# A change to a kernel

A Trainium2 kernel in raw Bass for eight cores. Each change is traced through the code before it is run; then its result is given, and at the end why.

## The inputs

From the reference program:

~~~python
D_MODEL = 1024
BATCH = 1
SEQ = 1024
DEPTH = 1
CHUNK = 64
RMS_EPS = 1e-6
LN_EPS = 1e-5
D_FF = 2816
DN_HEADS = 8
DN_DK = 128
DN_DV = 128
DN_CONV = 4
DN_QK = DN_HEADS * DN_DK
DN_V = DN_HEADS * DN_DV
GM_GROUPS = 8
GM_WIDTH = 1024
GM_CH = GM_WIDTH // GM_GROUPS
GM_CHUNK = 128
D_IN = 2 * DN_QK + 2 * DN_V + 2 * DN_HEADS + 2 * GM_WIDTH + 2 * D_MODEL
kernel_name = "hybrid_deltanet_gmlp_macaron"
_drawn_inputs = setup_inputs
def setup_inputs(seed: int = 0) -> dict:
    key = jax.random.key(seed)
    ks = iter(jax.random.split(key, 32))
    f32 = jnp.float32
    def dense(shape, fan_in):
        return jax.random.normal(next(ks), shape, f32) * (fan_in ** -0.5)
    def gain(shape):
        return 1.0 + 0.05 * jax.random.normal(next(ks), shape, f32)
    L = DEPTH
    x = jax.random.normal(next(ks), (BATCH, SEQ, D_MODEL), f32)
    ffn1_norm_w = gain((L, D_MODEL))
    ffn1_w_gate = dense((L, D_MODEL, D_FF), D_MODEL)
    ffn1_w_up = dense((L, D_MODEL, D_FF), D_MODEL)
    ffn1_w_down = dense((L, D_FF, D_MODEL), D_FF)
    mix_norm_w = gain((L, D_MODEL))
    w_in = dense((L, D_MODEL, D_IN), D_MODEL)
    dn_conv_w = dense((L, DN_CONV, 2 * DN_QK + DN_V), DN_CONV)
    dn_a_log = jnp.log(jax.random.uniform(next(ks), (L, DN_HEADS), f32, 1.0, 16.0))
    dt = jnp.exp(jax.random.uniform(next(ks), (L, DN_HEADS), f32, np.log(1e-3), np.log(1e-1)))
    dn_dt_bias = dt + jnp.log(-jnp.expm1(-dt))
    dn_out_norm_w = gain((L, DN_DV))
    dn_w_o = dense((L, DN_V, D_MODEL), DN_V)
    sgu_norm_w = gain((L, GM_WIDTH))
    sgu_norm_b = 0.02 * jax.random.normal(next(ks), (L, GM_WIDTH), f32)
    sgu_w_s = 0.5 * dense((L, GM_GROUPS, GM_CHUNK, GM_CHUNK), GM_CHUNK)
    sgu_b = gain((L, GM_GROUPS, GM_CHUNK))
    gmlp_w_o = dense((L, GM_WIDTH, D_MODEL), GM_WIDTH)
    w_out = dense((L, D_MODEL, D_MODEL), D_MODEL)
    ffn2_norm_w = gain((L, D_MODEL))
    ffn2_w_gate = dense((L, D_MODEL, D_FF), D_MODEL)
    ffn2_w_up = dense((L, D_MODEL, D_FF), D_MODEL)
    ffn2_w_down = dense((L, D_FF, D_MODEL), D_FF)
    final_norm_w = gain((D_MODEL,))
    return {"x": x, "ffn1_norm_w": ffn1_norm_w, "ffn1_w_gate": ffn1_w_gate, "ffn1_w_up": ffn1_w_up,
            "ffn1_w_down": ffn1_w_down, "mix_norm_w": mix_norm_w, "w_in": w_in, "dn_conv_w": dn_conv_w,
            "dn_a_log": dn_a_log, "dn_dt_bias": dn_dt_bias, "dn_out_norm_w": dn_out_norm_w,
            "dn_w_o": dn_w_o, "sgu_norm_w": sgu_norm_w, "sgu_norm_b": sgu_norm_b, "sgu_w_s": sgu_w_s,
            "sgu_b": sgu_b, "gmlp_w_o": gmlp_w_o, "w_out": w_out, "ffn2_norm_w": ffn2_norm_w,
            "ffn2_w_gate": ffn2_w_gate, "ffn2_w_up": ffn2_w_up, "ffn2_w_down": ffn2_w_down,
            "final_norm_w": final_norm_w}
def setup_inputs(seed=0):
    import zlib
    import numpy as np
    out = dict(_drawn_inputs(seed))
    spreads = {}
    factors = {'dn_out_norm_w': 3.534,
     'sgu_norm_w': 8.0,
     'sgu_norm_b': 32.94,
     'sgu_b': 3.664,
     'ffn2_norm_w': 3.222}
    for name, (base, spread) in spreads.items():
        noise = np.random.default_rng([zlib.crc32(name.encode()), seed]).standard_normal(out[name].shape)
        drawn = base * np.exp(spread * noise) if base else spread * noise
        out[name] = __import__('jax').numpy.asarray(drawn.astype(out[name].dtype))
    for name, factor in factors.items():
        out[name] = (out[name] * factor).astype(out[name].dtype)
    return out
~~~

## The kernel

This version passes the check below. Parts that the changes do not touch are left out, as marked.

~~~python
import concourse.bass as bass
import numpy as np
from concourse import mybir
from contextlib import ExitStack
P = 128
CORES = 8
SEQ = 1024
OWN = SEQ // CORES
HALVES = 2
HALF = SEQ // HALVES
D = 1024
DT = D // P
# ... lines 13 to 15 left out
HEADS = 8
TAPS = 4
C = 128
NCH = HALF // C
HG = 4
AB = 64
LANE_A = 32
B32 = 32
BLK = 512
NB = D // BLK
# ... lines 26 to 29 left out
LATE = 3
# ... lines 31 to 34 left out
V_N1, V_NM, V_N2, V_DT, V_AL, V_SBIAS, V_CW = 0, 8, 16, 24, 25, 26, 34
# ... lines 36 to 45 left out
        self.units, self.kts, self.at = [], [], {}
# ... lines 47 to 51 left out
        self.at[kind, p, i, g] = x
# ... lines 53 to 67 left out
        for kind, after in (("abT", 1), ("cum", 2)) + ((("xs", 1), ("xd", 3)) if p == 0 else ()):
# ... lines 69 to 96 left out
def spread_over(pieces, chunks, stages, chunk_weights):
# ... lines 98 to 100 left out
    scale = sum(map(cost, pieces)) / sum(weights)
# ... lines 102 to 109 left out
def build(nc, x, vec, cst, w_gate1, w_up1, w_down1, w_q, w_k, w_v, w_ba, w_mix, w_yb, w_ya, w_out, w_gu2, w_dn2,
# ... lines 111 to 120 left out
    with ctx:
        KB = 1024
        here = [(nc.sbuf_base + 63) // 64 * 64]
        def region(size):
            at = here[0]
            here[0] += (size + 31) // 32 * 32
            return at
        def tile(name, shape, dt, at):
            return nc.alloc_sbuf_tensor_at(name, shape, dt, offset=at)
        def new(name, shape, dt=f32):
            return tile(name, shape, dt, region(int(np.prod(shape[1:])) * 4))
        XH_AT, XL_AT, HH_AT, HL_AT, H_AT, K_AT, V_AT = (region(16 * KB) for _ in range(7))
        half = [P, DT, HALF]
        xh, xl = tile("xh", half, f32r, XH_AT), tile("xl", half, f32r, XL_AT)
        hh, hl = tile("hh", half, f32r, HH_AT), tile("hl", half, f32r, HL_AT)
        h = tile("h", half, f32, H_AT)
        kf, vf = tile("kf", half, f32, K_AT), tile("vf", half, f32, V_AT)
# ... lines 138 to 146 stand in the diff
        e_at = [DN_AT + 4 * KB]
        def tail_tile(name, dt):
            e_at[0] += 4 * KB
            assert e_at[0] <= DN_AT + DN_SIZE
            return tile(name, [P, DT * P], dt, e_at[0] - 4 * KB)
# ... lines 152 to 163 left out
            b = raw_of[n][0]
            seen[b] = seen.get(b, 0) + 1
            raw_fills.append(seen[b])
        GATE_AT = here[0]
# ... lines 168 to 174 stand in the diff
        st, bnst, consts, a_rate = new("st", [P, 16]), new("bnst", [P, 16]), new("consts", [P, 8]), new("a_rate", [P, 8])
        assert here[0] <= nc.sbuf_usable_end, (here[0], nc.sbuf_usable_end)
        def over(name, key, shape):
            return tile(name, shape, f32, DN_AT + dn_offset[key])
        dn_offset, o_ = {}, 0
        for key, t in dn.items():
            dn_offset[key] = o_
            o_ += int(np.prod(t.shape[1:])) * 4
        ab_z, ab_y, ab_t = (over(n, (k, 0), [P, HALF]) for n, k in (("ab_z", "X"), ("ab_y", "D"), ("ab_t", "AT")))
# ... lines 184 to 186 left out
        qf = tile("qf", [P, HEADS, OWN], f32, HH_AT)
        gv, gu, go = (tile(n, own, f32, HH_AT + 4 * KB * (j + 1)) for j, n in enumerate(("gv", "gu", "go")))
# ... lines 189 to 203 left out
        aux = [ctx.enter_context(nc.psum_tensor(f"aux{s}", [P, HALF], f32)) for s in range(4)]
        bank = {(g, n): aux[2 * g + n][:, :].rearrange("p (h i) -> p h i", h=HG) for g in range(2) for n in range(2)}
        bankc = {(g, n): aux[2 * g + n][:, 0:HG * B32].rearrange("p (h i) -> p h i", h=HG) for g in range(2) for n in range(2)}
        bank64 = {(g, n): aux[2 * g + n][:, 0:HG * 2 * B32].rearrange("p (h i) -> p h i", h=HG)
                  for g in range(2) for n in range(2)}
        bankt = {g: aux[2 * g][:, HALF // 2:HALF // 2 + HG * B32].rearrange("p (h i) -> p h i", h=HG) for g in range(2)}
        quad = [slice(B32 * b, B32 * b + B32) for b in range(P // B32)]
        def sem(name):
            return ctx.enter_context(nc.semaphore(name))
        w_loaded = [sem(f"w_loaded{s}") for s in range(RAW_RING_E)]
# ... lines 214 to 220 stand in the diff
        cv = {n: sem(f"conv_{n}") for n in ("in", "step", "done", "silu")}
# ... lines 222 to 229 stand in the diff
        tl = {n: sem(f"tail_{n}") for n in (
            "o_sq", "o_var", "o_root", "o_inv", "o_n", "on", "oT", "oh", "ol", "ya", "m", "mT", "mh", "ml", "h2", "n2_sq",
            "n2_var", "n2_root", "n2_inv", "h2T", "x2h", "x2l", "silu", "hid", "hidT", "hh", "hl", "h3", "nf_sq", "nf_var",
            "nf_sum", "nf_root", "nf_inv", "out")}
# ... lines 234 to 268 left out
        L2_Q = 2 * HEADS
        def dv(c, g):
            return 2 * c + g + 1
        def bc_mid(t, n):
            return t.unsqueeze(1).to_broadcast([P, n, t.shape[-1]])
        def bc_row(t, w):
            return t.unsqueeze(2).to_broadcast([P, t.shape[-1], w])
# ... lines 276 to 281 stand in the diff
            return slice((c % NCH) * C, (c % NCH) * C + C)
        LAST = 2 * NCH - 1
        lane = slice(LANE_A, LANE_A + HEADS)
        def l2_batch(p, b):
            return [(p * HEADS + hd, hd) for hd in range(HG * b, HG * b + HG)]
# ... lines 287 to 327 left out
        def _(sp):
            sp.dma_start(vecs[:, :], vec).then_inc(vec_in, 16)
# ... lines 330 to 387 left out
        def _(act):
            A = nc.scalar.activation
            done = [0]
            def splits(through):
                while done[0] <= min(through, len(plan.kts) - 1):
# ... lines 393 to 397 left out
                    A(his[b][:, 0:w], raws[r][:, 0:w], ACT.Copy).then_inc(w_hi_done, 1)
# ... lines 399 to 401 left out
            def square(i, k):
                if k:
                    act.wait_ge(nm["added"], DT * i + k)
                A(sq[:, :], h[:, k, :], ACT.Square).then_inc(nm["sq"], 1)
            def root(i, source, ready=None):
                act.wait_ge(*(ready or (nm["sums"], (i + 1) // 2 + 1)))
                A(col[i][:, 0:NCH], source[:, 0:NCH], ACT.Sqrt, bias=consts[:, 0:1], scale=1.0 / D).then_inc(nm["root"], 1)
            def broadcast(i, source, ready=None):
                act.wait_ge(*(ready or (nm["bc"], (i + 1) // 2 + 1)))
                A(rstd[i % 2][:, :], source[:, :], ACT.Copy).then_inc(nm["rstd"], 1)
            def ffn_piece(u):
# ... lines 413 to 416 left out
                elif u.kind == "up":
                    act.wait_ge(ff["prod"], ffi(u) + 1)
                    A(hh[:, u.i - sum(FF_GROUPS[:u.g]), :], up_s[:, :], ACT.Copy).then_inc(ff["hi"], 1)
                elif u.g == len(FF_GROUPS) - 1:
                    i = 2 * u.p + 1
                    act.wait_ge(ff["down"], dni(u) + 1)
                    A(xh[:, u.i, :], h[:, u.i, :], ACT.Copy, scale=vecs[:, V_NM + u.i:V_NM + u.i + 1]).then_inc(nm["hi"], 1)
                    square(i, u.i)
            def l2_inverse(batch):
                for e, j in batch:
                    act.wait_ge(l2["sum"], e + 1)
                    A(aux[j % HG][:, :], aux[j % HG][:, :], ACT.Ln, bias=consts[:, 2:3]).then_inc(l2["ln"], 1)
                for e, j in batch:
                    act.wait_ge(l2["ln"], e + 1)
                    A(aux[j % HG][:, :], aux[j % HG][:, :], ACT.Exp, scale=-0.5).then_inc(l2["inv"], 1)
            def l2_square(e, t, w):
                act.wait_ge(cv["silu"], conv_index[w] + 1)
                if e >= 2:
                    act.wait_ge(l2["sum"], e - 1)
                A((gate_s, up_s)[e % 2][:, :], t, ACT.Square).then_inc(l2["sq"], 1)
# ... lines 437 to 449 stand in the diff
                    a = acc[u.u % NACC]
                    if at == ("k", 1):
                        root(2 * p + 1, aux[0])
                    if u.kind == "ab":
                        broadcast(2 * p + 1, aux[0])
# ... lines 455 to 458 left out
                    if u.kind == "cum":
                        act.wait_ge(ab["gv"], 2 * p + 2)
                        A(eg[:, :], a[:, 0:NCH * HEADS], ACT.Exp).then_inc(ab["gact"], 1)
                        A(gl[:, :], a[:, NCH * HEADS:2 * NCH * HEADS], ACT.Exp).then_inc(ab["gact"], 1)
                        A(kd[:, :], kd[:, :], ACT.Exp).then_inc(ab["gact"], 1)
# ... lines 464 to 468 left out
                    if p == 0 and at == ("v", HEADS - 1):
                        act.wait_ge(acc_done, u.u + 1)
                        for k in range(DT):
                            act.wait_ge(x_in[1][k // (DT // 2)], 16)
                            A(xh[:, k, :], h[:, k, :], ACT.Copy, scale=vecs[:, V_N1 + k:V_N1 + k + 1]).then_inc(nm["hi"], 1)
# ... lines 474 to 483 left out
                    if at == ("k", 3):
                        beta_decay(p)
                    if at == ("k", 5):
                        l2_inverse(l2_batch(p, 0))
# ... lines 488 to 502 stand in the diff
                            last = A(dn["Xc", g][quad[b], :, :], bankc[g, 1][quad[b], :, :], ACT.Copy)
                        last.then_inc(ds["X5"], 1)
                    elif s == "u5":
                        act.wait_ge(ds["T"], (c * 5 + 4) * 2 + g + 1)
                        for b, q in enumerate(quad):
                            A(dn["TT", g][q, :, q], dn["TTc", g][q, :, :], ACT.Copy)
                        for b in range(2):
                            A(dn["Tf", g][quad[b], :, quad[b]], dn["Tc", g][quad[b], :, :], ACT.Copy)
                        act.wait_ge(ds["u5"], dv(c, g))
                        A(dn["TT", g][quad[0], :, quad[1]], bankc[g, 0][quad[0], :, :], ACT.Copy, scale=-1.0)
# ... lines 513 to 520 stand in the diff
                        A(dn["X6", g][64:128, :, :], bank64[g, 1][64:128, :, :], ACT.Copy).then_inc(ds["X6"], 1)
# ... lines 522 to 527 stand in the diff
                    if s < len(u.slots) - 1:
                        return
                rc = col[3][:, NCH - 1:NCH]
                o = slice(BLK * u.i, BLK * u.i + BLK)
                if u.kind in PROJ:
                    act.wait_ge(acc_done, u.u + 1)
                    dst = {"gv": gv, "gu": gu, "go": go, "ga": ga, "gb": gb}[u.kind]
                    f = {"gv": ACT.Gelu, "gu": ACT.Gelu, "go": ACT.Silu}.get(u.kind, ACT.Sigmoid)
                    A(dst[:, o], acc[u.u % NACC][:, :], f, scale=rc).then_inc(pr["act"], 1)
# ... lines 537 to 539 left out
                elif u.kind == "q" and u.i % HG == HG - 1:
# ... lines 541 to 545 left out
                    A((up_s, total)[b][:, :], t, ACT.Square).then_inc(l2["sq"], 1)
                elif u.kind == "qs" and u.i == NB - 1:
                    for b in range(NB):
                        t = acc[U["qs", 0, b, 0].u % NACC]
                        act.wait_ge(acc_done, U["qs", 0, b, 0].u + 1)
                        A(t[:, :], t[:, :], ACT.Ln, bias=consts[:, 2:3]).then_inc(l2["ln"], 1)
                    for b in range(NB):
                        t = acc[U["qs", 0, b, 0].u % NACC]
                        act.wait_ge(l2["ln"], L2_Q + b + 1)
                        A(t[:, :], t[:, :], ACT.Exp, scale=-0.5, bias=consts[:, 3:4]).then_inc(l2["inv"], 1)
                elif u.kind == "hT":
                    act.wait_ge(acc_done, u.u + 1)
                    A(ht[:, o], acc[u.u % NACC][:, :], ACT.Copy).then_inc(pr["hT"], 1)
# ... lines 559 to 562 left out
                if u.kind == "gu" and u.i == 0:
                    act.wait_ge(pr["var"], 1)
                    A(st[:, 2:3], st[:, 1:2], ACT.Sqrt, bias=consts[:, 1:2]).then_inc(pr["root"], 1)
            act.wait_ge(setup, 6)
            act.wait_ge(vec_in, 16)
            for k in range(DT):
                act.wait_ge(x_in[0][k], 16)
                A(xh[:, k, :], h[:, k, :], ACT.Copy, scale=vecs[:, V_N1 + k:V_N1 + k + 1]).then_inc(nm["hi"], 1)
# ... lines 571 to 595 left out
            for g in range(2):
                act.wait_ge(tl["o_var"], g + 1)
                A(st[:, 4 + HG * g:4 + HG * g + HG], st[:, 4 + HG * g:4 + HG * g + HG], ACT.Sqrt, bias=consts[:, 0:1],
                  scale=1.0 / P).then_inc(tl["o_root"], 1)
# ... lines 600 to 607 left out
            def tail_piece(u, s):
# ... lines 609 to 615 left out
                if (u, s) in h2_flips:
                    g = h2_flips[u, s]
                    act.wait_ge(tl["h2T"], g + 1)
                    for k in range(HG * g, HG * g + HG):
                        A(x2h[:, k, :], bank[g, 0][:, k % HG, :], ACT.Copy,
                          scale=vecs[:, V_N2 + k:V_N2 + k + 1]).then_inc(tl["x2h"], 1)
# ... lines 622 to 648 left out
        def _(dve):
            TT, TS, STT = nc.vector.tensor_tensor, nc.vector.tensor_scalar, nc.vector.scalar_tensor_tensor
            mult, add, sub = ALU.mult, ALU.add, ALU.subtract
# ... lines 652 to 663 left out
            def low(i, k, vcol):
                dve.wait_ge(nm["hi"], DT * i + k + 1)
                STT(xl[:, k, :], h[:, k, :], vecs[:, vcol + k:vcol + k + 1], xh[:, k, :].bitcast(f32), mult, sub)\
                    .then_inc(nm["ready"], 1)
# ... lines 668 to 688 left out
            def ffn_piece(u):
# ... lines 690 to 706 left out
                else:
# ... lines 708 to 711 left out
                    STT(h[:, u.i, :], a[:, :], 0.5, h[:, u.i, :], mult, add).then_inc(ff["down"], 1)
# ... lines 713 to 722 left out
            def conv(u):
# ... lines 724 to 726 left out
                dst = {"k": kf, "v": vf, "q": qf}[u.kind][:, u.i, :]
# ... lines 728 to 730 left out
                if u.p == 0 and conv_index[u]:
                    dve.wait_ge(pad, 2 + conv_index[u])
                src = conv_late if u in late else conv_in
                if u.kind == "q":
                    TT(src[:, 0:n + TAPS - 1], a[:, first:], rstd[1][:, first:], mult).then_inc(cv["in"], 1)
                else:
                    if u.p:
                        nc.vector.tensor_copy(src[:, 0:TAPS - 1], halo[:, row - HEADS, 0:TAPS - 1]).then_inc(pad, 1)
                    TT(src[:, TAPS - 1:TAPS - 1 + n], a[:, :], rstd[1][:, :], mult).then_inc(cv["in"], 1)
                    if u.p:
                        dve.wait_ge(pad, 2 + 2 * HEADS + row - HEADS + 1)
                dve.wait_ge(cv["in"], conv_index[u] + 1)
                tap = V_CW + row * TAPS
                step(TS(dst, src[:, TAPS - 1:TAPS - 1 + n], vecs[:, tap + TAPS - 1:tap + TAPS], None, mult))
                for j in range(TAPS - 2, -1, -1):
                    ins = STT(dst, src[:, j:j + n], vecs[:, tap + j:tap + j + 1], dst, mult, add)
                    if j:
                        step(ins)
                ins.then_inc(cv["done"], 1)
                if u.p == 0:
                    nc.vector.tensor_copy(halo[:, row - HEADS, 0:TAPS - 1], conv_in[:, n:n + TAPS - 1]).then_inc(pad, 1)
            def l2_scale(batch, t):
# ... lines 753 to 761 stand in the diff
                    nc.vector.memset(la[:, :], 0.0).then_inc(pad, 1)
                    dve.wait_ge(pad, 2)
                for u in kv[p]:
                    at = u.kind, u.i
                    a = acc[u.u % NACC]
                    if at == ("k", 1):
                        inverse(2 * p + 1)
                    if u.kind == "xs":
                        inverse(2)
# ... lines 771 to 791 stand in the diff
                            TT(ab_z[0:AB, :], acc[w.u % NACC][0:AB, :], rstd[1][0:AB, :], mult).then_inc(ab["z"], 1)
                        elif w in conv_index:
                            conv(w)
                    if u.slots:
# ... lines 796 to 806 stand in the diff
                    if at == ("v", 6 if p == 0 else HEADS - LATE - 1):
                        l2_scale(l2_batch(p, 1), lambda j: kf[:, j, :])
            def block_mask(n, part=slice(0, P)):
                return blocks[part, n, :].unsqueeze(1).to_broadcast([part.stop - part.start, HG, B32])
            def flat(t):
# ... lines 812 to 827 stand in the diff
                        dve.wait_ge(cv["done"], conv_index[U["v", c // NCH, last_v, 0]] + 1)
                        if c == 0:
                            dve.wait_ge(pad, 2 + 2 * HEADS)
                    for g, B in both:
                        dve.wait_ge(ds["tk"], dv(c, g))
                        TT(B("Ktm"), bank[g, 0], cols(kd, g, c), mult).then_inc(ds["Kd"], 1)
                elif s == "kk":
# ... lines 835 to 853 stand in the diff
                            last = TT(dn["TTc", g][q, :, :], dn["NT", g][q, :, q], block_mask(1, q), mult)
                        last.then_inc(ds["L0"], 1)
                    for g, B in both:
                        dve.wait_ge(ds["L0"], dv(c, g))
                        TT(B("TTc"), block_mask(0), B("TTc"), sub).then_inc(ds["TT"], 1)
                    for g, B in both:
                        dve.wait_ge(ds["TT"], c * 10 + g + 1)
                        nc.vector.transpose(flat(dn["Tc", g]), flat(dn["TTc", g])).then_inc(ds["T"], 1)
                elif s == "KS":
# ... lines 863 to 868 stand in the diff
                        dve.wait_ge(ds["V"], dv(c, g))
                        TT(B("V"), B("V"), B("X"), sub).then_inc(ds["Rr"], 1)
                elif s[:2] == "xp":
                    l = int(s[2])
                    for g, B in both:
                        dve.wait_ge(ds["xp"], (c * 4 + l - 1) * 2 + g + 1)
                        TT(B("Xc"), bankc[g, 1], block_mask(1 + l), mult).then_inc(ds["X"], 1)
                elif s[:2] == "up":
                    l = int(s[2])
                    for g, B in both:
                        dve.wait_ge(ds["up"], (c * 4 + l - 1) * 2 + g + 1)
                        dve.wait_ge(ds["T"], (c * 5 + l - 1) * 2 + g + 1)
                        TT(B("TTc"), B("TTc"), bankc[g, 0], sub).then_inc(ds["TT"], 1)
# ... lines 882 to 901 stand in the diff
                if s is not None:
                    ahead(u.slots[s])
                    if s < len(u.slots) - 1:
                        return
                o = slice(BLK * u.i, BLK * u.i + BLK)
                a = acc[u.u % NACC]
                a_h = a[:, :].rearrange("p (h i) -> p h i", h=HG)
                if u.kind == "qs" and u.i == NB - 1:
                    for b in range(NB):
                        t = qf[:, heads(b), :].rearrange("p h i -> p (h i)")
                        dve.wait_ge(l2["inv"], L2_Q + b + 1)
                        TT(t, t, acc[U["qs", 0, b, 0].u % NACC][:, :], mult).then_inc(l2["used"], 1)
                if u.kind == "gu" and u.i == 0:
                    for b in range(NB):
                        dve.wait_ge(pr["act"], b + 1)
                        nc.vector.bn_stats(bnst[:, 6 * b:6 * b + 6], gv[:, BLK * b:BLK * b + BLK]).then_inc(pr["bn"], 1)
                    dve.wait_ge(pr["bn"], NB)
                    nc.vector.bn_aggr(st[:, 0:2], bnst[:, 0:12]).then_inc(pr["var"], 1)
                if u.kind == "gu" and u.i == 1:
# ... lines 921 to 924 left out
                    TS(z[:, :], gv[:, :], st[:, 0:1], st[:, 3:4], sub, mult).then_inc(pr["z"], 1)
                    dve.wait_ge(pr["z"], 1)
                    dve.wait_ge(rows_in, 48)
                    TT(z[:, :], z[:, :], sw[:, :], mult).then_inc(pr["zw"], 1)
                    dve.wait_ge(pr["zw"], 1)
                    TT(z[:, :], z[:, :], sb[:, :], add).then_inc(pr["zs"], 1)
                    nc.vector.memset(w_st[:, :].rearrange("p (m t) -> p m t", m=HEADS)[GM_CHUNK_BLOCK:P, :, 0:GM_CHUNK_BLOCK],
                                     0.0).then_inc(pr["w_st"], 1)
                if u.kind == "go":
                    dve.wait_ge(pr["act"], PROJ.index("go") * NB + u.i + 1)
                    t = go[:, o].rearrange("p (h i) -> p h i", h=HG)
                    TT(t, t, bc_mid(dn_w[:, :], HG), mult).then_inc(pr["gd"], 1)
                if u.kind == "mix":
                    dve.wait_ge(acc_done, u.u + 1)
                    t = z[:, o].rearrange("p (h i) -> p h i", h=HG)
                    TT(t, a_h, bc_row(vecs[:, V_SBIAS + HG * u.i:V_SBIAS + HG * u.i + HG], P), add).then_inc(pr["mix_read"], 1)
                    dve.wait_ge(pr["mix_read"], u.i + 1)
                    dve.wait_ge(pr["act"], PROJ.index("gu") * NB + u.i + 1)
                    TT(z[:, o], z[:, o], gu[:, o], mult).then_inc(pr["sg"], 1)
                if u.kind == "sgT":
                    dve.wait_ge(pr["sgh"], u.i + 1)
                    TT(sgl[:, heads(u.i), :], a_h, sgh[:, heads(u.i), :].bitcast(f32), sub).then_inc(pr["sgl"], 1)
                if u.kind == "yb":
                    dve.wait_ge(acc_done, u.u + 1)
                    dve.wait_ge(pr["act"], PROJ.index("gb") * NB + u.i + 1)
                    TT(gb[:, o], a[:, :], gb[:, o], mult).then_inc(pr["yb"], 1)
            zero_total(0)
            dve.wait_ge(vec_in, 16)
            for k in range(DT):
                low(0, k, V_N1)
                if k == 0:
                    splits(1)
                add_square(0, k)
            dve.wait_ge(cst_in, 80)
            for u in ffn[0]:
                if u.u == 0:
# ... lines 961 to 966 stand in the diff
                for s in STAGES:
                    stage(c, s)
                    for u, _s in fill[c, s]:
                        ffn_piece(u)
            hidden_low()
            kv_pieces(1)
            for c in range(NCH, 2 * NCH):
# ... lines 974 to 988 left out
            for g in range(2):
# ... lines 990 to 992 left out
                TT(t.rearrange("p (h i) -> p h i", h=HG), bank[g, 1], bc_row(inv, P), mult).then_inc(tl["o_n"], 1)
            for g in range(2):
                t = on[:, BLK * g:BLK * g + BLK]
                dve.wait_ge(tl["o_n"], g + 1)
                dve.wait_ge(pr["gd"], NB)
                TT(t, t, go[:, BLK * g:BLK * g + BLK], mult).then_inc(tl["on"], 1)
            for u, part in kept[2:]:
                mid_piece(u, part)
            for g in range(2):
                dve.wait_ge(tl["oh"], g + 1)
                TT(ol[:, heads(g), :], bank[g, 0], oh[:, heads(g), :].bitcast(f32), sub).then_inc(tl["ol"], 1)
# ... lines 1004 to 1064 left out
        def _(pe):
            MM = nc.tensor.matmul
# ... lines 1067 to 1106 left out
            def sums(i, t, unit_done=None):
                pe.wait_ge(nm["added"], DT * i + DT)
# ... lines 1109 to 1123 left out
            def l2_sum(e, j):
                pe.wait_ge(l2["sq"], e + 1)
                MM(aux[j % HG][:, :], ones[:, :], (gate_s, up_s)[e % 2][:, :], start=True, stop=True).then_inc(l2["sum"], 1)
            def kv_pieces(p):
                if p:
                    pe.wait_ge(ds["S"], 2 * NCH)
                for u in kv[p]:
                    at = u.kind, u.i
# ... lines 1132 to 1136 left out
                    if at == ("k", 0):
                        sums(2 * p + 1, aux[0])
                    if at == ("k", 1):
                        spread(2 * p + 1, aux[0])
                    if u.kind == "k" and 2 <= u.i < 2 + HG:
                        if u.i == 2:
# ... lines 1143 to 1149 stand in the diff
                        last.then_inc(acc_done, 1)
                    if u.kind == "cum":
                        pe.wait_ge(ab["cols"], 2 * p + 2)
                        for j, t in enumerate((upper, ones)):
                            o = j * NCH * HEADS
                            last = MM(a[:, o:o + NCH * HEADS], t[:, :], la[:, :], start=True, stop=True)
                        last.then_inc(acc_done, 1)
                    if at in (("v", 1), ("v", 3 - p)):
                        for j in (0, 1) if u.i == 1 else (2, 3):
                            pe.wait_ge(l2["used"], p * HEADS + j + 1)
                            l2_sum(*l2_batch(p, 1)[j])
                    if u.kind == "xs":
                        sums(2, a, acc_done)
                    if u.kind == "xd":
                        spread(2, a, acc_done)
# ... lines 1165 to 1181 stand in the diff
                        for hd in range(HG):
# ... lines 1183 to 1189 stand in the diff
                        if c == LAST:
                            pe.wait_ge(l2["used"], L2_Q + NB)
                            pe.wait_ge(ds["Kd"], dv(c, g))
                            for hd in range(HG):
                                last = MM(bank[g, 0][:, hd, :], k_(g, hd), qf[:, HG * g + hd, :], start=True, stop=True)
                            last.then_inc(ds["qk"], 1)
                    elif s == "KS":
                        if c == LAST:
                            pe.wait_ge(ds["AT"], g + 1)
                        pe.wait_ge(ds["Kd"], dv(c, g))
# ... lines 1200 to 1208 stand in the diff
                                last = MM(bankc[g, 1][q, hd, :], B("NT")[q, hd, q], B("Tc")[q, hd, :], start=True, stop=True)
                        last.then_inc(ds["xp"], 1)
                    elif s[:2] == "up":
                        l = int(s[2])
                        pe.wait_ge(ds["X"], (c * 4 + l - 1) * 2 + g + 1)
                        if l == 1:
                            pe.wait_ge(ds["eKS"], dv(c, g))
# ... lines 1216 to 1219 left out
                        last.then_inc(ds["up"], 1)
                    elif s == "x5":
                        pe.wait_ge(ds["T"], (c * 5 + 4) * 2 + g + 1)
# ... lines 1223 to 1227 left out
                        last.then_inc(ds["x5"], 1)
                    elif s == "u5":
                        pe.wait_ge(ds["X5"], dv(c, g))
# ... lines 1231 to 1237 left out
                        last.then_inc(ds["u5"], 1)
                        for hd in range(HG):
                            last = nc.tensor.transpose(bank[g, 1][:, hd, :], vf[:, HG * g + hd, t], ident[:, :])
                        last.then_inc(ds["tv"], 1)
                    elif s == "x6":
                        pe.wait_ge(ds["T5"], dv(c, g))
                        pe.wait_ge(ds["V"], dv(c, g))
# ... lines 1245 to 1248 left out
                        last.then_inc(ds["x6"], 1)
                    elif s == "u6":
                        pe.wait_ge(ds["X6"], dv(c, g))
# ... lines 1252 to 1255 left out
                        last.then_inc(ds["u6"], 1)
                    elif s == "TR":
                        pe.wait_ge(ds["Rr"], dv(c, g))
                        pe.wait_ge(ds["T6"], dv(c, g))
                        for hd in range(HG):
                            last = MM(bank[g, 0][:, hd, :], B("TT")[:, hd, :], B("V")[:, hd, :], start=True, stop=True)
                        last.then_inc(ds["TR"], 1)
                    elif s == "Kv":
                        pe.wait_ge(ds["vn"], dv(c, g))
                        if c < LAST:
                            for hd in range(HG):
# ... lines 1267 to 1276 stand in the diff
                a4 = acc[u.u % NACC][:, :].rearrange("p (h i) -> p h i", h=HG)
                if u.kind == "v":
                    features(u, xh, xl)
                elif u.kind in PROJ:
                    positions(u, s, lambda k: xh[:, k, own_at], lambda k: xl[:, k, own_at])
                elif u.kind == "q":
                    features(u, xh, xl)
                elif u.kind == "qs":
                    bank_free(u)
                    pe.wait_ge(l2["sq"], L2_Q + u.i + 1)
                    MM(acc[u.u % NACC][:, :], ones[:, :], (up_s, total)[u.i][:, :], start=True, stop=True).then_inc(acc_done, 1)
# ... lines 1288 to 1313 left out
            def hidden_flip(b):
# ... lines 1315 to 1317 left out
                else:
                    pe.wait_ge(tl["x2l"], DT)
# ... lines 1320 to 1368 left out
def _masks():
    i = np.arange(P)
    later = (i[None, :] >= i[:, None]).astype(np.float32)
    bound = np.where(later > 0, 0.0, -1e30).astype(np.float32)
# ... lines 1373 to 1375 left out
    up = (r >> 1 == c >> 1) & (r & 1 == 0) & (c & 1 == 1)
# ... lines 1377 to 1393 left out
    for at, name in ((V_N1, "ffn1_norm_w"), (V_NM, "mix_norm_w"), (V_N2, "ffn2_norm_w")):
# ... lines 1395 to 1433 left out
~~~

## The check

Each version is built for the chip and then run in the instruction-level simulator with its race detector on. The run must end, and the outputs must be finite and agree with the reference within bounds. A version can fail by a data race, a semaphore race, a deadlock, NaN or inf, wrong values, a read of memory that it has not written, or a refusal by the build. The simulator fills memory that was never written with NaN and refuses most reads of bytes that still belong to an earlier tile.

## Change 1, to the kernel above

~~~diff
--- before.py
+++ after.py
@@ -138,9 +138,10 @@
         DN_AT = here[0]
         dn = {(n, g): new(f"dn_{n}{g}", [P, HG, w]) for n, w in (
             ("S", P), ("TT", P), ("Tf", 2 * B32), ("X", P), ("D", P), ("AT", P), ("Ktm", P), ("V", P), ("NT", P),
-            ("LU", P), ("TTc", B32), ("Tc", B32), ("Xc", B32), ("X6", 2 * B32)) for g in range(2)}
+            ("TTc", B32), ("Tc", B32), ("Xc", B32), ("X6", 2 * B32)) for g in range(2)}
         DN_SIZE = here[0] - DN_AT
         bound, blocks = new("bound", [P, P]), new("blocks", [P, 6, B32])
+        bound_r, ident_r = new("bound_r", [P, P], f32r), new("ident_r", [P, P], f32r)
         raws = [new(f"w_raw{s}", [P, DT * P]) for s in range(RAW_RING)]
         his = [new(f"w_hi{s}", [P, DT * P], f32r) for s in range(SPLIT_RING)]
         los = [new(f"w_lo{s}", [P, DT * P], f32r) for s in range(SPLIT_RING)]
@@ -168,7 +169,7 @@
         gate_s, up_s, total = (new(n, [P, HALF]) for n in ("gate_s", "up_s", "total"))
         rstd = [new(f"rstd{n}", [P, HALF]) for n in range(2)]
         vecs, ident, upper, ones = new("vecs", [P, V_ALL]), new("ident", [P, P]), new("upper", [P, P]), new("ones", [P, P])
-        beta, la, gcol, eg, kd, gl = (new(n, [P, NCH * HEADS]) for n in ("beta", "la", "gcol", "eg", "kd", "gl"))
+        lnb, la, ngb, eg, kd, gl = (new(n, [P, NCH * HEADS]) for n in ("lnb", "la", "ngb", "eg", "kd", "gl"))
         dn_w = new("dn_w", [P, P])
         halo = new("halo", [P, 2 * HEADS, 4])
         col = [new(f"col{n}", [P, 8]) for n in range(6)]
@@ -214,7 +215,7 @@
         w_hi_done, w_ready, w_ready_pool, w_used, acc_done = sem("w_hi_done"), sem("w_ready"), sem("w_ready_pool"), sem("w_used"), sem("acc_done")
         x_in = [[sem(f"x_in{p}_{k}") for k in range((DT, 2)[p])] for p in range(HALVES)]
         vec_in, cst_in, rows_in, fw_in = sem("vec_in"), sem("cst_in"), sem("rows_in"), sem("fw_in")
-        setup, delta_zero, pad = sem("setup"), sem("delta_zero"), sem("pad")
+        setup, delta_zero, pad, masks_r = sem("setup"), sem("delta_zero"), sem("pad"), sem("masks_r")
         carrier, out_sem = sem("carrier"), sem("out_sem")
         nm = {n: sem(f"norm_{n}") for n in ("hi", "ready", "sq", "zero", "added", "sums", "root", "inv", "diag", "bc", "rstd")}
         ff = {n: sem(f"ffn_{n}") for n in ("gate", "silu", "up", "prod", "hi", "ready", "down")}
@@ -222,8 +223,8 @@
         l2 = {n: sem(f"l2_{n}") for n in ("sq", "sum", "ln", "inv", "used")}
         ab = {n: sem(f"ab_{n}") for n in ("z", "act", "dve", "t", "cols", "g", "gv", "gact")}
         ds = {n: sem(f"dn_{n}") for n in (
-            "LU", "G", "argA", "arg", "D", "tk", "Kd", "kk", "NTa", "NT", "L0", "TT", "T", "EG", "qk", "AT", "qd", "tv", "V",
-            "KS", "eKS", "Rr", "xp", "X", "up", "x5", "X5", "u5", "T5", "x6", "X6", "u6", "T6", "TR", "vn", "o", "Kv", "Sg",
+            "G", "D", "tk", "Kd", "kk", "NT", "L0", "TT", "T", "qk", "AT", "qS", "qd", "tv", "V",
+            "KS", "eKS", "Rr", "xp", "X", "up", "x5", "X5", "u5", "T5", "x6", "X6", "u6", "T6", "TR", "vn", "o", "Kv",
             "S")}
         pr = {n: sem(f"proj_{n}") for n in ("act", "hT", "bn", "var", "root", "inv", "z", "zw", "zs", "w_st", "gd", "mix",
                                             "mix_read", "sg", "sgT", "sgh", "sgl", "yb")}
@@ -276,6 +277,9 @@
         def cols(t, g, c):
             o = (c % NCH) * HEADS + HG * g
             return bc_row(t[:, o:o + HG], P)
+        def head_col(t, g, c, hd):
+            o = (c % NCH) * HEADS + HG * g + hd
+            return t[:, o:o + 1]
         def heads(g):
             return slice(HG * g, HG * g + HG)
         def own_chunk(c):
@@ -437,13 +441,12 @@
             def beta_decay(p):
                 act.wait_ge(ab["z"], p + 1)
                 A(ab_y[0:AB, :], ab_z[0:AB, :], ACT.Copy).then_inc(ab["act"], 1)
-                A(ab_t[lane, :], ab_z[lane, :], ACT.Abs, bias=vecs[lane, V_DT:V_DT + 1]).then_inc(ab["act"], 1)
+                A(ab_t[0:AB, :], ab_z[0:AB, :], ACT.Abs, bias=vecs[0:AB, V_DT:V_DT + 1]).then_inc(ab["act"], 1)
                 A(a_rate[lane, 0:1], vecs[lane, V_AL:V_AL + 1], ACT.Exp).then_inc(ab["act"], 1)
-                act.wait_ge(ab["act"], 6 * p + 3)
-                A(ab_t[lane, :], ab_t[lane, :], ACT.Exp, scale=-1.0).then_inc(ab["act"], 1)
-                act.wait_ge(ab["act"], 6 * p + 4)
-                A(ab_t[lane, :], ab_t[lane, :], ACT.Ln, bias=consts[lane, 4:5]).then_inc(ab["act"], 1)
-                A(ab_y[0:HEADS, :], ab_y[0:HEADS, :], ACT.Sigmoid).then_inc(ab["act"], 1)
+                act.wait_ge(ab["act"], 5 * p + 2)
+                A(ab_t[0:AB, :], ab_t[0:AB, :], ACT.Exp, scale=-1.0).then_inc(ab["act"], 1)
+                act.wait_ge(ab["act"], 5 * p + 4)
+                A(ab_t[0:AB, :], ab_t[0:AB, :], ACT.Ln, bias=consts[0:AB, 4:5]).then_inc(ab["act"], 1)
             def kv_pieces(p):
                 for u in kv[p]:
                     at = u.kind, u.i
@@ -488,15 +491,15 @@
                     if at == ("v", 4 - 2 * p):
                         l2_inverse(l2_batch(p, 1))
             def stage(c, s):
-                if s == "G" and c == LAST:
-                    for g in range(2):
-                        act.wait_ge(ds["G"], dv(c, g))
-                        A(dn["V", g][:, :, :], bank[g, 1], ACT.Exp).then_inc(ds["EG"], 1)
                 for g in range(2):
                     B = lambda n: dn[n, g][:, :, :]
                     if s == "G":
-                        act.wait_ge(ds["arg"], dv(c, g))
-                        A(B("D"), B("X"), ACT.Exp).then_inc(ds["D"], 1)
+                        act.wait_ge(ds["G"], dv(c, g))
+                        if c:
+                            act.wait_ge(ds["NT"], dv(c - 1, g))
+                        for hd in range(HG):
+                            last = A(dn["D", g][:, hd, :], bank[g, 1][:, hd, :], ACT.Exp, bias=head_col(ngb, g, c, hd))
+                        last.then_inc(ds["D"], 1)
                     elif s == "x5":
                         act.wait_ge(ds["x5"], dv(c, g))
                         for b in (1, 3):
@@ -513,8 +516,6 @@
                         A(dn["TT", g][quad[2], :, quad[3]], bankc[g, 0][quad[2], :, :], ACT.Copy, scale=-1.0)
                         A(dn["Tf", g][quad[1], :, quad[0]], bankt[g][quad[1], :, :], ACT.Copy, scale=-1.0).then_inc(ds["T5"], 1)
                         act.wait_ge(ds["tv"], dv(c, g))
-                        if c == LAST:
-                            act.wait_ge(ds["qd"], g + 1)
                         A(B("V"), bank[g, 1], ACT.Copy).then_inc(ds["V"], 1)
                     elif s == "x6":
                         act.wait_ge(ds["x6"], dv(c, g))
@@ -522,6 +523,10 @@
                     elif s == "u6":
                         act.wait_ge(ds["u6"], dv(c, g))
                         A(dn["TT", g][0:64, :, 64:128], bank64[g, 0][0:64, :, :], ACT.Copy, scale=-1.0).then_inc(ds["T6"], 1)
+                    elif s == "TR":
+                        act.wait_ge(ds["TR"], dv(c, g))
+                        act.wait_ge(ds["Rr"], dv(c, g))
+                        A(B("X"), bank[g, 0], ACT.Copy).then_inc(ds["vn"], 1)
             def mid_piece(u, s):
                 if s is not None:
                     ahead(u.slots[s])
@@ -753,9 +758,6 @@
                 for e, j in batch:
                     dve.wait_ge(l2["inv"], e + 1)
                     TT(t(j), t(j), aux[j % HG][:, :], mult).then_inc(l2["used"], 1)
-            def log_decay(c):
-                for g in range(2):
-                    TT(dn["LU", g][:, :, :], bc_mid(upper[:, :], HG), cols(la, g, c), mult).then_inc(ds["LU"], 1)
             def kv_pieces(p):
                 if p == 0:
                     nc.vector.memset(conv_in[:, 0:TAPS - 1], 0.0).then_inc(pad, 1)
@@ -771,21 +773,20 @@
                     if u.kind == "abT":
                         dve.wait_ge(acc_done, u.u + 1)
                         t = a[:, 0:NCH * AB].rearrange("p (c x) -> p c x", c=NCH)
-                        for dst, lanes in ((beta, slice(0, HEADS)), (la, lane)):
+                        for dst, lanes in ((lnb, slice(0, HEADS)), (la, lane)):
                             nc.vector.tensor_copy(dst[:, :].rearrange("p (c h) -> p c h", c=NCH), t[:, :, lanes])\
                                 .then_inc(ab["cols"], 1)
                     if u.kind == "cum":
                         dve.wait_ge(acc_done, u.u + 1)
-                        nc.vector.tensor_copy(gcol[:, :], a[:, 0:NCH * HEADS]).then_inc(ab["gv"], 1)
+                        dve.wait_ge(ab["cols"], 2 * p + 2)
+                        TT(ngb[:, :], lnb[:, :], a[:, 0:NCH * HEADS], sub).then_inc(ab["gv"], 1)
                         dve.wait_ge(ab["gv"], 2 * p + 1)
-                        TT(kd[:, :], a[:, NCH * HEADS:2 * NCH * HEADS], gcol[:, :], sub).then_inc(ab["gv"], 1)
+                        TT(kd[:, :], a[:, NCH * HEADS:2 * NCH * HEADS], ngb[:, :], add).then_inc(ab["gv"], 1)
                     if u.kind == "ab":
                         dve.wait_ge(nm["rstd"], 2 * p + 1 + 1)
-                    if at == ("v", HEADS - 1 - p * LATE):
-                        log_decay(NCH * p)
-                        if p == 0:
-                            for k in range(DT):
-                                low(2, k, V_N1)
+                    if at == ("v", HEADS - 1) and p == 0:
+                        for k in range(DT):
+                            low(2, k, V_N1)
                     for w in evacuated(p, u):
                         if w.kind == "ab":
                             dve.wait_ge(acc_done, w.u + 1)
@@ -796,11 +797,14 @@
                         ahead(u.slots[0])
                     if at == ("k", 5):
                         dve.wait_ge(ab["z"], p + 1)
-                        dve.wait_ge(ab["act"], 6 * p + 6)
+                        dve.wait_ge(ab["act"], 5 * p + 5)
                         TS(ab_y[lane, :], ab_z[lane, :], vecs[lane, V_DT:V_DT + 1], 0.0, add, ALU.max).then_inc(ab["dve"], 1)
-                        dve.wait_ge(ab["dve"], 3 * p + 1)
+                        TS(ab_y[0:HEADS, :], ab_z[0:HEADS, :], 0.0, None, ALU.min).then_inc(ab["dve"], 1)
+                        dve.wait_ge(ab["dve"], 5 * p + 1)
                         TT(ab_y[lane, :], ab_y[lane, :], ab_t[lane, :], add).then_inc(ab["dve"], 1)
-                        dve.wait_ge(ab["dve"], 3 * p + 2)
+                        dve.wait_ge(ab["dve"], 5 * p + 2)
+                        TT(ab_y[0:HEADS, :], ab_y[0:HEADS, :], ab_t[0:HEADS, :], sub).then_inc(ab["dve"], 1)
+                        dve.wait_ge(ab["dve"], 5 * p + 3)
                         TS(ab_y[lane, :], ab_y[lane, :], a_rate[lane, 0:1], -1.0, mult, mult).then_inc(ab["dve"], 1)
                     if at == ("k", 7):
                         l2_scale(l2_batch(p, 0), lambda j: kf[:, j, :])
@@ -812,16 +816,7 @@
                 return t[:, :, :].rearrange("p h i -> p (h i)")
             def stage(c, s):
                 both = [(g, lambda n, g=g: dn[n, g][:, :, :]) for g in range(2)]
-                if s == "G":
-                    for g, B in both:
-                        dve.wait_ge(ds["G"], dv(c, g))
-                        if c == LAST:
-                            dve.wait_ge(ds["EG"], g + 1)
-                        TT(B("X"), bank[g, 1], cols(gcol, g, c), sub).then_inc(ds["argA"], 1)
-                    for g, B in both:
-                        dve.wait_ge(ds["argA"], dv(c, g))
-                        TT(B("X"), B("X"), bc_mid(bound[:, :], HG), ALU.min).then_inc(ds["arg"], 1)
-                elif s == "tk":
+                if s == "tk":
                     if c % NCH == 0:
                         dve.wait_ge(ab["gact"], 3 * (c // NCH) + 3)
                         last_v = HEADS - 1 - (LATE if c else 0)
@@ -835,19 +830,11 @@
                     for g, B in both:
                         dve.wait_ge(ds["D"], dv(c, g))
                         dve.wait_ge(ds["kk"], dv(c, g))
-                        TT(B("NT"), bank[g, 1], B("D"), mult).then_inc(ds["NTa"], 1)
-                    for g, B in both:
-                        dve.wait_ge(ds["NTa"], dv(c, g))
-                        TT(B("NT"), B("NT"), cols(beta, g, c), mult).then_inc(ds["NT"], 1)
+                        TT(B("NT"), bank[g, 1], B("D"), mult).then_inc(ds["NT"], 1)
                     if c == LAST:
                         for g, B in both:
                             dve.wait_ge(ds["qk"], g + 1)
                             TT(B("AT"), bank[g, 0], B("D"), mult).then_inc(ds["AT"], 1)
-                        for g, B in both:
-                            dve.wait_ge(ds["AT"], g + 1)
-                            dve.wait_ge(ds["EG"], g + 1)
-                            dve.wait_ge(l2["used"], L2_Q + NB)
-                            TT(B("D"), qf[:, heads(g), :], B("V"), mult).then_inc(ds["qd"], 1)
                     for g, B in both:
                         dve.wait_ge(ds["NT"], dv(c, g))
                         for q in quad:
@@ -863,6 +850,11 @@
                     for g, B in both:
                         dve.wait_ge(ds["KS"], dv(c, g))
                         TT(B("X"), bank[g, 0], cols(eg, g, c), mult).then_inc(ds["eKS"], 1)
+                    if c == LAST:
+                        for g, B in both:
+                            dve.wait_ge(ds["qS"], g + 1)
+                            dve.wait_ge(ds["AT"], g + 1)
+                            TT(B("D"), bank[g, 1], cols(eg, g, c), mult).then_inc(ds["qd"], 1)
                 elif s == "x6":
                     for g, B in both:
                         dve.wait_ge(ds["eKS"], dv(c, g))
@@ -882,20 +874,13 @@
                     for g, B in both:
                         dve.wait_ge(ds["TT"], (c * 5 + l) * 2 + g + 1)
                         nc.vector.transpose(flat(dn["Tc", g]), flat(dn["TTc", g])).then_inc(ds["T"], 1)
-                elif s == "x5" and (c + 1) % NCH:
-                    log_decay(c + 1)
-                elif s == "TR":
-                    for g, B in both:
-                        dve.wait_ge(ds["TR"], dv(c, g))
-                        TT(B("X"), bank[g, 0], cols(beta, g, c), mult).then_inc(ds["vn"], 1)
                 elif s == "Kv" and c < LAST:
                     for g, B in both:
-                        dve.wait_ge(ds["KS"], dv(c, g))
-                        TT(B("S"), B("S"), cols(gl, g, c), mult).then_inc(ds["Sg"], 1)
-                    for g, B in both:
-                        dve.wait_ge(ds["Sg"], dv(c, g))
                         dve.wait_ge(ds["Kv"], dv(c, g))
-                        TT(B("S"), B("S"), bank[g, 0], add).then_inc(ds["S"], 1)
+                        for hd in range(HG):
+                            state = dn["S", g][:, hd, :]
+                            last = STT(state, state, head_col(gl, g, c, hd), bank[g, 0][:, hd, :], mult, add)
+                        last.then_inc(ds["S"], 1)
             def mid_piece(u, s):
                 if u in late:
                     conv(u)
@@ -961,6 +946,8 @@
                     inverse(0)
                 ffn_piece(u)
             hidden_low()
+            nc.vector.tensor_copy(bound_r[:, :], bound[:, :]).then_inc(masks_r, 1)
+            nc.vector.tensor_copy(ident_r[:, :], ident[:, :]).then_inc(masks_r, 1)
             kv_pieces(0)
             dve.wait_ge(delta_zero, 6)
             for c in range(NCH):
@@ -1143,7 +1130,7 @@
                             pe.wait_ge(nm["rstd"], 2 * p + 1 + 1)
                         l2_sum(*l2_batch(p, 0)[u.i - 2])
                     if u.kind == "abT":
-                        pe.wait_ge(ab["dve"], 3 * p + 3)
+                        pe.wait_ge(ab["dve"], 5 * p + 5)
                         for c in range(NCH):
                             last = nc.tensor.transpose(a[:, AB * c:AB * c + AB], ab_y[0:AB, c * P:c * P + P],
                                                        ident[0:AB, 0:AB])
@@ -1165,17 +1152,21 @@
             def stage(c, s):
                 t = own_chunk(c)
                 k_ = lambda g, hd: kf[:, HG * g + hd, t]
-                if s == "G" and c % NCH == 0:
+                if s == "G" and c == 0:
+                    pe.wait_ge(masks_r, 2)
+                    pe.wait_ge(delta_zero, 6)
+                if s == "tk" and c % NCH == 0:
                     pe.wait_ge(l2["used"], HEADS * (c // NCH + 1))
-                    pe.wait_ge(delta_zero, 6)
                 if s == "u5" and c % NCH == 0:
                     pe.wait_ge(cv["silu"], conv_index[U["v", c // NCH, HEADS - 1, 0]] + 1)
                 for g in range(2):
                     B = lambda n: dn[n, g]
                     if s == "G":
-                        pe.wait_ge(ds["LU"], dv(c, g))
-                        MM(aux[2 * g + 1][:, :], ones[:, :], B("LU")[:, :, :].rearrange("p h i -> p (h i)"),
-                           start=True, stop=True).then_inc(ds["G"], 1)
+                        MM(bank[g, 1], ident_r[:, :], bc_mid(bound_r[:, :], HG), start=True, stop=False)
+                        for hd in range(HG):
+                            last = MM(bank[g, 1][:, hd, :], head_col(la, g, c, hd).to_broadcast([P, P]), upper[:, :],
+                                      start=False, stop=hd == HG - 1)
+                        last.then_inc(ds["G"], 1)
                     elif s == "tk":
                         if c:
                             pe.wait_ge(ds["S"], dv(c - 1, g))
@@ -1183,7 +1174,7 @@
                             last = nc.tensor.transpose(bank[g, 0][:, hd, :], k_(g, hd), ident[:, :])
                         last.then_inc(ds["tk"], 1)
                     elif s == "kk":
-                        pe.wait_ge(ds["argA"], dv(c, g))
+                        pe.wait_ge(ds["D"], dv(c, g))
                         for hd in range(HG):
                             last = MM(bank[g, 1][:, hd, :], k_(g, hd), k_(g, hd), start=True, stop=True)
                         last.then_inc(ds["kk"], 1)
@@ -1200,9 +1191,16 @@
                         for hd in range(HG):
                             last = MM(bank[g, 0][:, hd, :], k_(g, hd), B("S")[:, hd, :], start=True, stop=True)
                         last.then_inc(ds["KS"], 1)
+                        if c == LAST:
+                            pe.wait_ge(ds["NT"], dv(c, g))
+                            for hd in range(HG):
+                                last = MM(bank[g, 1][:, hd, :], qf[:, HG * g + hd, :], B("S")[:, hd, :], start=True, stop=True)
+                            last.then_inc(ds["qS"], 1)
                     elif s[:2] == "xp":
                         l = int(s[2])
                         pe.wait_ge(ds["T"], (c * 5 + l - 1) * 2 + g + 1)
+                        if c == LAST and l == 1:
+                            pe.wait_ge(ds["qd"], g + 1)
                         carry()
                         for hd in range(HG):
                             for q in quad:
@@ -1267,10 +1265,10 @@
                                 last = MM(bank[g, 0][:, hd, :], B("Ktm")[:, hd, :], B("X")[:, hd, :], start=True, stop=True)
                             last.then_inc(ds["Kv"], 1)
                         else:
-                            pe.wait_ge(ds["qd"], g + 1)
+                            MM(bank[g, 1], ident[:, :], B("D")[:, :, :], start=True, stop=False)
                             for hd in range(HG):
-                                MM(bank[g, 1][:, hd, :], B("D")[:, hd, :], B("S")[:, hd, :], start=True, stop=False)
-                                last = MM(bank[g, 1][:, hd, :], B("AT")[:, hd, :], B("X")[:, hd, :], start=False, stop=True)
+                                last = MM(bank[g, 1][:, hd, :], B("AT")[:, hd, :], B("X")[:, hd, :], start=False,
+                                          stop=hd == HG - 1)
                             last.then_inc(ds["o"], 1)
             own_at = slice(OWN0, HALF)
             def mid_piece(u, s):
~~~

### Trace

1. Hunks in order.
- `LU` leaves `dn`, and `bound_r` and `ident_r` (f32r) arrive.
- `beta`/`gcol` become `lnb`/`ngb`.
- Semaphores: `masks_r` and `qS` are added; `LU`, `argA`, `arg`, `NTa`, `EG`, `Sg` go.
- `head_col` is added.
- ACT `beta_decay` goes from 6 to 5 increments, on rows 0:64.
- ACT stage G computes `D` directly from `bank[g, 1]`. The EG block and the `qd` wait before `V` go. A TR stage writes `X`.
- DVE: `log_decay` is gone, `cum` computes `ngb` and `kd`, the ab chain makes 5 increments, stage G is gone, one `NT` product stays, `qd` moves to KS, and Kv uses `STT`.
- DVE fills `bound_r` and `ident_r`.
- PE: the abT wait is 5p+5. The `l2["used"]` wait moves from G to tk. G becomes five matmuls with no `LU` wait. kk waits `D`. `qS` is added at LAST, xp1 waits `qd`, and the output group is rebuilt.

2. Space. `LU` was 2 × 4·128·4 = 4096 B; the two masks add 1024 B. The total shrinks. `DN_SIZE` is now 2 × (8·2048 + 1024 + 3·512 + 1024) = 39936 B, down from 44032. Tail tiles start 4 KiB in, so 8 fit and a ninth would end at 40960 and trip `assert e_at[0] <= DN_AT + DN_SIZE`. The number of tail tiles is on left-out lines, so this stays open.

3. `beta_decay` counts. Copy, Abs, rate Exp, Exp and Ln make 5. The wait 5p+2 covers Abs, and 5p+4 covers the in-place Exp. ScalarE is strict FIFO, so these name fixed instructions. DVE waits 5p+5. On DVE: softplus max (1), min (2), lane add (3), head sub (4), rate (5); the waits 5p+1, 5p+2, 5p+3 match, and PE waits 5p+5. Counts agree.

4. Is the algebra right? Log-sigmoid is min(z,0) − ln(1+e^−|z|). The Abs bias takes `vecs[0:AB, V_DT]`, which must be zero in rows 0 to 7; that packing is left out. `ngb` = ln β − g, so D = exp(g_i − g_j + ln β_j + bound). NT and AT carry β_j, and `kd` = g_last − g + ln β carries it into `Ktm`. `X` therefore needs no β factor. The result is equivalent.

5. The G group. The first matmul, with `start=True`, spreads bound over all 512 columns; four later ones add the prefix sum of `la`, using a broadcast `la` column as stationary and `upper` as moving. One clear at the head, then additions, is the rule the Trainium skill's PSUM page gives. Masked entries stay −1e30 and Exp gives 0. The Trainium skill does not say a zero-step stationary is refused. `masks_r` ≥ 2 covers the new masks, and `la` is covered by PE's `ab["cols"]` wait at cum.

6. `D` reuse. ACT waits `NT` of chunk c−1 before overwriting. In chunk 4, `D` of group 0 is also `ab_y`; its reader, the abT transpose, precedes G on PE, and ACT waits `ds["G"]`. Ordered.

7. `X` written by ACT at TR: the `Rr` wait puts it after DVE's read at x6. DVE's next write waits KS, which follows Kv on PE. Ordered.

8. LAST. `qS` writes `bank[g, 1]` after `NT` is ready, so kk has been read. DVE turns it into `D` after `AT`, and xp1 waits `qd` before rewriting the bank. The identity matmul then adds `D` under AT·X. No second start clears the group. Sound.

9. Kv: each `state` is read and written in place elementwise, with `bank[g, 0]` as the only PSUM tensor. KS of this chunk precedes Kv on PE, so the removed KS wait is covered. The final `.then_inc` on FIFO DVE covers all four heads.

10. Now G's write to `bank[g, 1]`, which is `aux[1]` and `aux[3]`. Within a half, the last readers are ACT's copies to `V` and `X6`, and PE waited `X6` at u6. Chunks 1 to 3 and 5 to 7 are safe.

11. What about the first chunk of each half? `l2_sum` fills `aux[j % HG]`: batch 1 has j = 4 to 7, so heads 5 and 7 occupy `aux[1]` and `aux[3]`. ACT runs Ln and Exp in place there. DVE reads them in `TT(t(j), t(j), aux[j % HG][:, :], mult).then_inc(l2["used"], 1)`, at v6 for p = 0 and at v4 for p = 1. The old G waited `l2["used"]` ≥ 8 or 16, and also `LU`, which DVE issued after that scaling. Both are gone from G.

12. Could G come after tk, where the wait now stands? `STAGES` is left out and not in the diff. In the old code the only printed guard for tk's read of scaled `kf` was the wait under `s == "G"`, so G comes first; otherwise tk would have been unguarded there.

13. Half 1 by hand. PE's kv units end at v4 (`HEADS - LATE - 1`). PE's `l2["used"]` waits in kv are `p * HEADS + j + 1`, j = 0 to 3: 9 to 12, batch 0 only. Values 13 to 16 are awaited only at tk. At c = 4, G prints no wait: `masks_r` and `delta_zero` stand under `c == 0`. DVE does the batch-1 scaling at its v4, after `ahead` and the evacuations, so v4's weights and free bank do not depend on it. Nothing printed keeps G's `MM(bank[g, 1], ...)` for g = 0 behind DVE's read of `aux[1]` for head 5, used value 14. For `aux[3]` it is value 16.

14. Half 0. At c = 0, `masks_r` is raised before `kv_pieces(0)` and `delta_zero` is unrelated to the scaling. The v7 unit needs banks and weights that can be ready before the v6 scaling. The helper bodies are left out, but no printed wait closes it. This is the same hazard, met earlier in the run: PE writes `aux[1]` while DVE may still read it.

15. The consequence is a bank touched by a TensorE write and a VectorE read with no order between them. The PSUM page warns that such a pair is a collision, and that the reader gets wrong data. The wait at tk comes one stage too late.

16. Weighing: the algebra, counts and LAST rewrite hold. The tail-tile assert and the `vecs` rows are unseen possibilities. The printed fault is the unordered G write over l2 inverses in `aux[1]`/`aux[3]` at chunks 0 and 4. The forecast is that the race detector stops at that pair.

Verdict before the run: it fails with a data race (chance of passing: 8 in 100).

### Result

The version failed with a data race.

~~~text
PsumBankConflict: PSUM bank conflict (core 0): PE WRITE(aux1) and the earlier Activation WRITE(aux1) both use PSUM bank 5, partitions 0-31, and nothing orders them: the earlier instruction is Activation instruction #558 and engine PE is only synchronized with Activation instructions through #551.
Prior Instruction I-2257 : ACT Activation wait:S[l2_ln]>=14 out=[dt.float32@aux1_set:[[512, 128], [1, 512]]] in=[dt.float32@aux1_set:[[512, 128], [1, 512]], 0, -0.5, 0] func=ActivationFunctionType.Exp  update:S[l2_inv]++1
Current Instruction I-11995 :  PE Matmult out=[dt.float32@aux1_set:[[512, 128], [1, 512]]] in=[dt.float32r@bound_r_84_set:[[128, 128], [0, 4], [1, 128]], dt.float32r@ident_r_85_set:[[128, 128], [1, 128]]] start_tensor_calc=True stop_tensor_calc=False tile_size=(128, 128) tile_position=(0, 0) 
~~~

## Trying a fix

Step 13 found this fault: `l2_ln` >= 14 is the Exp for e = 13, head 5 of half 1, and PE's mask matmul at chunk 4 rewrites `aux1`, knowing Activation only through #551, not #558. The `l2["used"]` wait belongs at G, for both halves.

~~~diff
--- before.py
+++ after.py
@@ -1156,5 +1156,5 @@
                     pe.wait_ge(masks_r, 2)
                     pe.wait_ge(delta_zero, 6)
-                if s == "tk" and c % NCH == 0:
+                if s == "G" and c % NCH == 0:
                     pe.wait_ge(l2["used"], HEADS * (c // NCH + 1))
                 if s == "u5" and c % NCH == 0:
~~~

Counts 8 and 16 come after DVE's last scaling read, which itself follows every Exp, so both `aux1` and `aux3` are free. The kernel before the change had the same wait at G, so no deadlock is expected, and tk likely still follows it. The remaining risks are an alias on left-out lines that the `LU` wait once ordered, and the unseen zero rows of `vecs`. Both seem small beside the closed fault. Chance of passing: 83 in 100.

The patched version passed the check.

The run confirms that with the moved wait `G` is ordered behind the inverses at both halves' first chunks; the patched version was not run on a chip. It cures the fault. It gives up the overlap of the first `G` in half 1 with the last scalings, group 0 waiting for heads 6 and 7 too. That `tk` follows `G` was a guess at left-out lines, which the clean run supports.

## Why change 1 failed

Two engines on one bank and quadrant must be ordered: the message and the PSUM page of the Trainium skill give that rule. Before the change the `l2["used"]` wait, 8 or 16, stood in front of `G`; the change moved it to `tk`, after the matmuls of `G` had already written the bank. By that page a chip does not arbitrate: an overlap raises `PSUM_COLLISION` and mostly drops the ACT write. By the code, a DVE read after the matmul would scale `kf` by mask and decay sums.

The trace in hindsight. The forecast of a data race was right. Step 13 decided it, with the right head, bank and counts 12, 14 and 16.

Step 11 is false for half 1 in "which DVE issued after that scaling": `log_decay` ran at v4 ahead of `l2_scale` in the same iteration. Only half 0 had it later, v7 against v6. In half 1 the `l2["used"]` wait was the only printed one that gave that order.

Step 14's "met earlier in the run" is not borne out: the report is of half 1. Whether half 0 is ordered rests on left-out lines, so "at chunks 0 and 4" in step 16 is shown only for chunk 4.

Step 16's "stops at that pair" is false if it means the TensorE write and VectorE read of step 15: the named pair is a PE write and an ACT write. The DVE read is a further, unreported pair.

Step 12's inferred stage order is supported: the patched version passed with no `l2["used"]` wait of its own at `tk`. That run also settles the tail-tile assert of step 2 and, for its values, step 4's `vecs` rows.

To carry over. When a stage's first PSUM write is rebuilt and a wait moves to a later stage, list every earlier user of that bank, scratch uses before the loop included, and check the highest count awaited before the new write at each half's first chunk.
